# A change to a kernel

A Trainium2 kernel in raw Bass. Each change is traced through the code before it is run; then its result is given, and at the end why.

## The inputs

From the reference program:

~~~python
D_MODEL = 1024
BATCH = 1
SEQ = 512
DEPTH = 1
GRID_W = 64
CTX_LEN = 256
EPS = 1e-6
NA_HEADS = 8
HEAD_DIM = 64
NA_WIDTH = NA_HEADS * HEAD_DIM
NA_ROWS = 8
NA_COLS = 16
ROPE_THETA = 10000.0
SSD_HEADS = 8
SSD_HEAD_DIM = 64
SSD_WIDTH = SSD_HEADS * SSD_HEAD_DIM
SSD_GROUPS = 2
SSD_STATE = 128
SSD_CONV = 3
SSD_CHUNK = 128
GN = SSD_GROUPS * SSD_STATE
XBC_WIDTH = SSD_WIDTH + 2 * GN
MIX_WIDTH = NA_WIDTH + SSD_WIDTH
IN_WIDTH = 3 * NA_WIDTH + SSD_WIDTH + XBC_WIDTH + 2 * SSD_HEADS
D_FF = 2816
FFN_CONV = 3
N_MIXERS = 2
ATT_Q_HEADS = 16
ATT_KV_HEADS = 4
ATT_GROUP = ATT_Q_HEADS // ATT_KV_HEADS
ATT_HEAD_DIM = 64
WINDOW = 128
ATT_BLOCK = 128
REL_BUCKETS = 32
REL_MAX_DIST = 128
RET_HEADS = 4
RET_QK_DIM = D_MODEL // RET_HEADS
RET_V_DIM = 2 * RET_QK_DIM
RET_CHUNK = 128
ROPE_BASE = 10000.0
FFN_HIDDEN = -(-8 * D_MODEL // (3 * 256)) * 256
_drawn_inputs = setup_inputs
def setup_inputs(seed=0):
    out = dict(first_inputs(seed))
    for name, value in second_inputs(seed + 1).items():
        if name != "x":
            out[name + "_2"] = value
    return out
def setup_inputs(seed=0):
    import zlib
    import numpy as np
    out = dict(_drawn_inputs(seed))
    spreads = {}
    factors = {'ctx': 17.372,
     'rpb': 7.085,
     'ssd_conv_b': 8.0,
     'ssd_d': 8.0,
     'ffn_conv_b': 8.0,
     'att_sink_2': 8.0,
     'mix_norm_pre_2': 4.493,
     'mix_norm_post_2': 3.291,
     'ffn_norm_pre_2': 3.019,
     'ffn_norm_post_2': 4.415,
     'c_ctx': 5.075}
    for name, (base, spread) in spreads.items():
        noise = np.random.default_rng([zlib.crc32(name.encode()), seed]).standard_normal(out[name].shape)
        drawn = base * np.exp(spread * noise) if base else spread * noise
        out[name] = __import__('jax').numpy.asarray(drawn.astype(out[name].dtype))
    for name, factor in factors.items():
        out[name] = (out[name] * factor).astype(out[name].dtype)
    return out
~~~

## The kernel

This version passes the check below. Parts that the changes do not touch are left out, as marked.

~~~python
from contextlib import ExitStack
import concourse.bass as bass
import numpy as np
from concourse import mybir
ALU = mybir.AluOpType
ACT = mybir.ActivationFunctionType
F32 = mybir.dt.float32
F32R = mybir.dt.float32r
AX_X = mybir.AxisListType.X
P = 128
D = 1024
DC = D // P
S = 512
CTX = 256
ROWS = 8
EPS = 1e-6
NA_HEADS = 8
NA_COLS = 16
# ... lines 19 to 22 left out
BUCKETS, MAX_DIST, WINDOW = 32, 128, 128
NEG = -1e30
BLK = 2048
# ... lines 26 to 29 left out
COLS = {"q": 0, "k": 512, "v": 1024, "z": 1536, "xs": 2048, "b": 2560, "c": 2816}
N_CTX = 14
DT_COL = 3072
# ... lines 33 to 38 stand in the diff
               ("ffnpost", 8), ("ssdnorm", 4), ("conv", 32), ("d", 4), ("fconv", 4 * FC), ("adab", 48),
               ("adab2", 48), ("cvec", 16), ("c2", 8), ("sink", 16), ("dtb", 16), ("alog", 16), ("relb", 16)]:
    PCOL[_n] = (_at, _w)
    _at += _w
NPAR = _at
CCOL, _at = {}, 0
for _n, _w in [("ident", 128), ("trif", 128), ("trib", 128), ("ones", 128), ("mean", 128), ("mean512", 128), ("eps", 1), ("epseps", 1)]:
    CCOL[_n] = (_at, _w)
    _at += _w
NCON = _at
ARENA = 28672
A_HCTX, A_ACC1, A_VT, A_VCT, A_XSCT, A_BCT = 0, 2048, 6144, 8192, 9216, 10240
A_KT, A_KCT, A_X, A_XST, A_BT, A_CT, A_COS, A_SIN, A_TMP = 10752, 12800, 13824, 17920, 19968, 20992, 22016, 22528, 23040
A_QT, A_ZT, A_CON2, A_HCH = 13824, 25088, 17920, 13824
# ... lines 53 to 62 left out
        self.eng, self.sem, self.n, self.turn = eng, sem, 0, 0
# ... lines 64 to 68 left out
        self.turn, self.per, self.at = i * per, per, self.n
    def end(self, turns):
        assert self.n - self.at == self.per, (self.n - self.at, self.per)
        self.n, self.turn = self.at + self.per * turns, 0
def build(nc, T):
    es = ExitStack()
    with es:
        def sb(name, shape, dt=F32):
            return es.enter_context(nc.sbuf_tensor(name, shape, dt))
        def sem(name):
            return es.enter_context(nc.semaphore(name))
        ps = [es.enter_context(nc.psum_tensor(f"bank{i}", [P, 512], F32)) for i in range(8)]
# ... lines 81 to 83 left out
        h_hi = sb("h_hi", [P, DC, S], F32R)
        h_lo = sb("h_lo", [P, DC, S], F32R)
        ada = sb("ada_ring", [P, 2 * BLK])
        par = sb("params", [P, NPAR])
        con = sb("constants", [P, NCON])
        wdt = sb("w_dt", [P, DC * 16])
# ... lines 90 to 93 left out
        with nc.sbuf_tensor("arena", [P, ARENA], F32) as arena:
# ... lines 95 to 105 left out
        def view4(tensor, at, a, b, c):
            return tensor[:, at:at + a * b * c].rearrange("p (a b c) -> p a b c", b=b, c=c)
        def A(at, *dims):
            return view(arena, at, *dims)
        def par_(name, rows=P):
# ... lines 111 to 113 left out
        ident, trif, trib, ones = con_("ident"), con_("trif"), con_("trib"), con_("ones")
# ... lines 115 to 129 left out
        par_in, con_in, x_in, ctx_in, wdt_in, x_again, cs_in, con2_in = map(sem, (
            "par_in", "con_in", "x_in", "ctx_in", "wdt_in", "x_again", "cs_in", "con2_in"))
        raw_in = [sem(f"raw_in{s}") for s in range(2)]
        ada_in = [sem(f"ada_in{s}") for s in range(2)]
        row_in = [sem(f"row_in{s}") for s in range(4)]
        hi_done, lo_done = sem("hi_done"), sem("lo_done")
        half_used = sem("half_used")
        tile_free = sem("tile_free")
        rot_done = sem("rot_done")
        ctx_done, ctx_free = sem("ctx_done"), sem("ctx_free")
        silu_done, ada_used = sem("silu_done"), sem("ada_used")
        row_done, row_out, modt_done, mod_ready = sem("row_done"), sem("row_out"), sem("modt_done"), sem("mod_ready")
        dve_ch = sem("dve_chain")
        sq_done, sq_used, mean_done = sem("sq_done"), sem("sq_used"), sem("mean_done")
        xn_done, aff_done, h_low = sem("xn_done"), sem("aff_done"), sem("h_low")
        hctx_high, hctx_low = sem("hctx_high"), sem("hctx_low")
        tap_done, tap_silu = sem("tap_done"), sem("tap_silu")
        dt_done, dt_act, dt_dve = sem("dt_done"), sem("dt_act"), sem("dt_dve")
# ... lines 148 to 154 stand in the diff
        g_hi, g_split = sem("g_hi"), sem("g_split")
        out_done = sem("out_done")
        xrt_ps, xrt_out, prow_ps, prow_out = sem("xrt_ps"), sem("xrt_out"), sem("prow_ps"), sem("prow_out")
# ... lines 158 to 164 stand in the diff
                                           "diff", "dmin", "dexp", "e", "bcf", "m", "y", "yf", "yz", "sq", "mean", "root", "yn", "hi", "lo")}
        brow_dram = nc.dram_tensor("bias_rows", (16, 512), F32, kind="Internal").ap()
        copies_dram = nc.dram_tensor("bias_copies", (16, P, 512), F32, kind="Internal").ap()
        block = es.enter_context(nc.Block())
        row_slot = [ada[:, 0:BLK], ada[:, BLK:], A(A_ACC1, BLK), A(A_ACC1 + BLK, BLK)]
# ... lines 170 to 182 stand in the diff
        hc_hi, hc_lo = view(over, A_HCH - A_OVER, DC, CTX), view(over, A_HCH - A_OVER + DC * CTX, DC, CTX)
        aside = {b: (over[:, at:at + BLK], over[:, at + BLK:at + 2 * BLK]) for b, at in A_ASIDE.items()}
        def high_aside(act, b):
            act.wait_ge(raw_in[b % 2], 16 * (b // 2 + 1))
            nc.scalar.activation(aside[b][0], w_raw[b % 2][:], ACT.Copy).then_inc(hi_done, 1)
        def low_aside(pool, b):
            pool.wait_ge(hi_done, b + 1)
            for q in range(4):
                part = slice(q * 512, q * 512 + 512)
                last = nc.gpsimd.tensor_tensor(aside[b][1][:, part], w_raw[b % 2][:, part], aside[b][0][:, part], ALU.subtract)
            last.then_inc(lo_done, 1)
        def load_ada(eng, src, c, off=0):
            eng.wait_ge(ada_used, c - 1 + off)
            s = c % 2
            eng.dma_start(ada[:, s * BLK:(s + 1) * BLK], src).then_inc(ada_in[s], 16)
        def load_block(sp, b, off=0):
            if b >= 2 or not isinstance(off, int):
                sp.wait_ge(lo_done, (b - 1) + off)
            src = T["w"][bass.ds(b + off, 1)].rearrange("a p n -> p (a n)")
            sp.dma_start(w_raw[b % 2][:], src).then_inc(raw_in[b % 2], 16)
# ... lines 203 to 207 left out
        def low(pool, b, off=0, used=None):
# ... lines 209 to 211 left out
            for q in range(4):
                part = slice(q * 512, q * 512 + 512)
                last = nc.gpsimd.tensor_tensor(w_lo[b % 2][:, part], w_raw[b % 2][:, part], w_hi[b % 2][:, part], ALU.subtract)
            last.then_inc(lo_done, 1)
        def chunk_products(b, ft, bank, k, first=0, final=DC - 1):
            hi, lo = (w[b % 2][:, :].rearrange("p (f k n) -> p f k n", f=2, k=DC) for w in (w_hi, w_lo))
# ... lines 218 to 220 left out
        def products(pe, b, ft, bank, off=0):
# ... lines 222 to 241 left out
        def down_products(pe, b, off, gslot, bank_free=None):
            pe.wait_ge(lo_done, b + 1 + off)
            hi, lo = (w[b % 2][:, :].rearrange("p (k f n) -> p k f n", k=2, f=DC) for w in (w_hi, w_lo))
# ... lines 245 to 263 left out
        def row_product(w, slot, k, t, h, start, stop):
            part, cols = slice(t * P, t * P + P), slice(512 * h, 512 * h + 512)
# ... lines 266 to 286 left out
        def squares(act, r, c, src, buf, n=S, scale=1.0):
# ... lines 288 to 303 left out
        def mean(pe, r, buf, bank, n=S):
# ... lines 305 to 322 left out
        def root(act, r, bank, n=S, eps="eps"):
# ... lines 324 to 328 left out
        def spread(pe, r, bank, n=S, of=None):
            if of is None:
                pe.wait_ge(scale_done, r + 1)
            col = rcol[r] if of is None else of
# ... lines 333 to 335 left out
        def affine(act, m, gain, shift, xn, hb, aside=None, turned=None):
            for c in range(DC):
                k = 8 * m + c
                act.wait_ge(xn_done, k + 1)
                src = turned(c) if turned else xn[:, c % 2, :] if m else X[:, c, :]
# ... lines 341 to 346 left out
                nc.scalar.activation(hb[:, c % 2, :], src, ACT.Identity, bias=shift(c),
                                     scale=gain(c)).then_inc(aff_done, 1)
                if c == 2 and aside:
                    aside()
        def normalise(dve, link, m, src, xn, hb, bank, gain, shift, aside=None):
# ... lines 352 to 374 left out
        wdt_ready, hctx_scaled, xr_done, v2_done, v2_free, mod2_ready, wdt_h = map(sem, (
# ... lines 376 to 386 left out
        for c in range(2):
            TR.append(([vcT[:, f, c * 128:(c + 1) * 128] for f in range(4)], vctx[:, c, :]))
        for c in range(2):
            TR.append(([xscT[:, f, c * 128:(c + 1) * 128] for f in range(4)], xtok[:, 4 + c, :]))
        for c in range(0, 6, 2):
            src = [(bT, k * 128) if k < 4 else (bcT, (k - 4) * 128) for k in (c, c + 1)]
            TR.append(([v[:, f, at:at + 128] for v, at in src for f in range(2)],
                       btok[:, c:c + 2, :].rearrange("p a b -> p (a b)")))
        N_TR = len(TR)
# ... lines 396 to 407 stand in the diff
                    pe.wait_ge(tile_free, 20 + G)
# ... lines 409 to 455 stand in the diff
                u = 2 * G + odd
                act.wait_ge(s["nmax"], u + 1)
                if u >= 4:
                    act.wait_ge(s["ptr"], u - 3)
                nc.scalar.activation(prob1[u % 4], ps[SCORE1[u % 4]][:, :], ACT.Exp, scale=-1.0, bias=neg_max[:, u % 16:u % 16 + 1],
                                     accum_out=row_sum[:, u % 16:u % 16 + 1]).then_inc(s["probs"], 1)
            def copy(G, odd):
                u = 2 * G + odd
                act.wait_ge(s["ptr"], u + 1)
                if u == 0:
                    act.wait_ge(tile_free, 23)
# ... lines 467 to 499 stand in the diff
                two = slice(2 * G % 16, 2 * G % 16 + 2)
# ... lines 501 to 518 stand in the diff
                        dve.wait_ge(hi_done, B_OUT + 2)
                    part = slice(q * 512, q * 512 + 512)
# ... lines 521 to 526 stand in the diff
                pool.wait_ge(s["rinv"], u // 2 + 1)
                nc.gpsimd.tensor_scalar(prob1[u % 4], prob1[u % 4], row_inv[:, u % 16:u % 16 + 1], 1.0,
                                        ALU.mult, ALU.mult).then_inc(s["norm"], 1)
        NG = 16
        q2, k2 = view(over, A2_Q - A_OVER, QH, 512), view4(over, A2_K - A_OVER, 4, 2, 512)
        b2 = view4(arena, A2_BIAS, 2, 4, 384)
        prob2, pt2 = A(A2_PROB, 8, 384), view4(arena, A2_PT, 2, 3, 512)
        vt2, vtok2 = view(ada, 0, 2, 512), view4(ada, 1024, 4, 4, 64)
        SCORE2, O_AHEAD = (4, 5, 6), ((2, 0), (2, 1), (3, 0))
        def span2(G):
            g, t = G // 4, G % 4
            lo, hi = max(t - 1, 0), min(t + 1, 3) + 1
# ... lines 539 to 544 left out
        def attention2_pe(pe, ahead):
            s = at2
            def scores(G, hq):
                g, t, lo, hi = span2(G)
# ... lines 549 to 555 left out
            def turn(G, hq):
                g, t, lo, hi = span2(G)
                pe.wait_ge(s["norm"], 4 * G + hq + 1)
                if G == 0:
                    pe.wait_ge(tile_free, F_QKV + 9 + hq)
                else:
                    pe.wait_ge(*((s["pt_act"], 3 * G - 2 + hq) if hq < 3 else (s["pt_dve"], G)))
                for kb in range(hi - lo):
                    part = slice(kb * 128, (kb + 1) * 128)
                    last = nc.tensor.transpose(ps[hq][:, part], prob2[:, (4 * G + hq) % 8, part], ident)
                last.then_inc(s["ptr"], 1)
            def weigh(G):
                g, t, lo, hi = span2(G)
# ... lines 569 to 606 left out
        def pair_of(G, pair):
            at = 4 * (G % 4) + 2 * pair
            return slice(at, at + 2)
        def attention2_act(act, ahead):
            s = at2
            def exp(G, hq):
                g, t, lo, hi = span2(G)
# ... lines 614 to 629 left out
            def out_high(G):
                act.wait_ge(s["pv"], G + 1)
                nc.scalar.activation(out2(G, h_hi), ps[7][:, 0:256].rearrange("p (a n) -> p a n", a=2), ACT.Copy).then_inc(s["ohi"], 1)
# ... lines 633 to 685 left out
            def inverse(G, pair):
                two = pair_of(G, pair)
                dve.wait_ge(s["sinke"], 2 * G + pair + 1)
                link(nc.vector.tensor_tensor(row_sum[:, two], row_sum[:, two], sink_e[:, two], ALU.add))
                nc.vector.reciprocal(row_inv[:, two], row_sum[:, two]).then_inc(s["rinv"], 1)
            def out_low(G):
                dve.wait_ge(s["ohi"], G + 1)
                nc.vector.tensor_tensor(out2(G, h_lo), ps[7][:, 0:256].rearrange("p (a n) -> p a n", a=2), out2(G, h_hi), ALU.subtract)\
                    .then_inc(s["olo"], 1)
# ... lines 695 to 736 left out
        def attention2_pool(pool):
            s = at2
            for G in range(NG):
# ... lines 740 to 746 left out
                if G in (8, 9, 10, 11):
                    if G == 8:
                        pool.wait_ge(hi_done, B_O + 2)
                    part = slice((G - 8) * 512, (G - 8) * 512 + 512)
# ... lines 751 to 797 left out
        def ssd_pe(pe):
# ... lines 799 to 807 left out
            def sums(c):
# ... lines 809 to 814 left out
                for d in range(2):
# ... lines 816 to 818 left out
                    for h in range(HEADS):
                        col = dtok[:, c, 16 + 8 * d + h:17 + 8 * d + h]
# ... lines 821 to 841 left out
                last.then_inc(sd["y"], 1)
            def y_mean(c):
                pe.wait_ge(sd["sq"], c + 1)
# ... lines 845 to 850 stand in the diff
                for n in range(4):
                    chunk_products(B_OUT + n // 2, n % 2, ps[n], k)
# ... lines 853 to 859 stand in the diff
            pe.wait_ge(sd["e"], 8)
            pe.wait_ge(sd["diff"], 8)
            lead_half(0)
# ... lines 863 to 905 left out
        def ssd_dve(dve, link):
# ... lines 907 to 920 left out
            def exponents(n):
# ... lines 922 to 934 left out
                for half in range(2):
                    col = cscol[:, d, c * 8 + 4 * half:c * 8 + 4 * half + 4].unsqueeze(2).to_broadcast([P, 4, 128])
# ... lines 937 to 944 left out
            def y_out(c):
                dve.wait_ge(sd["y"], c + 1)
                for f in range(4):
                    dst = xsT[:, f, c * 128:(c + 1) * 128]
# ... lines 949 to 975 left out
        def _(sp):
            sp.dma_start(par[:], T["par"]).then_inc(par_in, 16)
            for k in range(8):
                if k >= 4:
                    sp.wait_ge(ada_used, k - 3)
                sp.dma_start(row_slot[k % 4], T["ada1"][k]).then_inc(row_in[k % 4], 16)
                if k == 1:
                    sp.dma_start(con[:], T["con"]).then_inc(con_in, 16)
                    sp.dma_start(wdt[:], T["wdt"]).then_inc(wdt_in, 16)
                if k == 3:
                    sp.dma_start(X, T["x"].rearrange("p (c n) -> p c n", c=DC)).then_inc(x_in, 16)
                if k == 5:
                    sp.dma_start(HC, T["ctx"].rearrange("p (c n) -> p c n", c=DC)).then_inc(ctx_in, 16)
# ... lines 989 to 991 left out
            load_ada(sp, T["ada1"][9], 9)
            sp.dma_start(arena[:, A_COS:A_COS + 1024], T["cs"]).then_inc(cs_in, 16)
            sp.wait_ge(h_low, 8)
            sp.dma_start(arena[0:32, A_CON2:A_CON2 + 1024], T["con2"]).then_inc(con2_in, 16)
            load_block(sp, 2)
            load_block(sp, 3)
            sp.wait_ge(brow_sb, 1)
            sp.dma_start(brow_dram, brow).then_inc(brow_out, 16)
# ... lines 1000 to 1009 stand in the diff
            sp.dma_start(copies_dram, src).then_inc(copies_out, 16)
            sp.wait_ge(sd["y"], 4)
            sp.dma_start(XR, T["x"].rearrange("p (c n) -> p c n", c=DC)).then_inc(x_again, 16)
            with sp.Fori(0, 11) as i:
                for u in range(2):
                    load_block(sp, B_UP + u, 2 * i)
                    load_ada(sp, T["ada2"][bass.ds(u + 2 * i, 1)].rearrange("a p n -> p (a n)"), 24 + u, 2 * i)
# ... lines 1017 to 1028 left out
            def load_bias2(g):
                src = bass.AP(tensor=copies_dram.tensor, offset=4 * g * 512 * P + P - 1, ap=[[511, P], [512 * P, 4], [1, 384]])
                sp.dma_start(b2[:, g % 2], src).then_inc(bias2_in[g % 2], 16)
# ... lines 1032 to 1038 left out
            for g in (2, 3):
                sp.wait_ge(at2["nmax"], 16 * (g - 1))
# ... lines 1041 to 1046 left out
            for t in range(4):
                sp.wait_ge(add_left, 4 + t + 1)
                sp.dma_start(T["out"][:, t, 0:512], XRT[:, t, 0:512]).then_inc(out_done, 16)
                sp.wait_ge(add_right, 4 + t + 1)
                sp.dma_start(T["out"][:, t, 512:D], XRT[:, t, 512:D]).then_inc(out_done, 16)
            sp.wait_ge(out_done, 16 * 8)
        @block.gpsimd
        def _(pool):
            def lows(b0, blocks):
                with pool.Fori(0, blocks // 2) as i:
                    low(pool, b0, 2 * i)
                    low(pool, b0 + 1, 2 * i)
            low(pool, 0)
# ... lines 1060 to 1067 stand in the diff
            ssd_pool()
            lows(B_OUT + 2, 32)
            def plain_sum(f):
# ... lines 1071 to 1073 left out
                else:
                    pool.wait_ge(sqf_used, f)
                    nc.gpsimd.tensor_tensor(SQF[:, 2, :], SQF[:, 2, :], SQF[:, f % 2, :], ALU.add).then_inc(sqf_used, 1)
# ... lines 1077 to 1104 left out
        def _(pe):
# ... lines 1106 to 1118 left out
            rows = A(A_ACC1, 2048)
# ... lines 1120 to 1127 left out
            def ctx_product(n, off=0):
                hi, lo = (w[(n // 2) % 2][:, :].rearrange("p (f k n) -> p f k n", f=2, k=DC) for w in (w_hi, w_lo))
# ... lines 1130 to 1199 left out
                nc.tensor.matmul(ps[5][:, 96:192], ones, dtok[:, :, 16:32], start=True, stop=True).then_inc(sd["cs"], 1)
# ... lines 1201 to 1704 left out
        def _(dve):
            link = Chain(dve, dve_ch)
            def add_ada1(c):
                s = c % 2
                dve.wait_ge(ada_in[s], 16 * (c // 2 - 3))
                for f in range(2):
                    at, src = 2 * (c - 8) + f, ada[:, s * BLK + f * D:s * BLK + (f + 1) * D]
# ... lines 1712 to 1714 left out
            def add_ada2(j, off=0):
                s = j % 2
                dve.wait_ge(ada_in[s], 16 * ((24 + j) // 2 - 3) + 8 * off)
                for f in range(2):
                    src = ada[:, s * BLK + f * D:s * BLK + (f + 1) * D]
# ... lines 1720 to 1723 left out
                two = bass.ds(2 * j + 2 * off, 2)
# ... lines 1725 to 1745 left out
            for c in range(DC):
                dve.wait_ge(aff_done, c + 1)
                nc.vector.tensor_tensor(h_lo[:, c, :], HB1[:, c % 2, :], h_hi[:, c, :], ALU.subtract).then_inc(h_low, 1)
                if c == 1:
                    dve.wait_ge(scale_out, 2)
                    nc.vector.tensor_tensor(HC, HC, ps[5][:, 0:CTX].unsqueeze(1).to_broadcast([P, DC, CTX]), ALU.mult).then_inc(hctx_scaled, 1)
# ... lines 1752 to 1755 left out
            for c in range(0, DC, 2):
                dve.wait_ge(hctx_high, 2 * c + 4)
                nc.vector.tensor_tensor(hc_lo[:, c:c + 2, :], HC[:, c:c + 2, :], hc_hi[:, c:c + 2, :], ALU.subtract).then_inc(hctx_low, 1)
            dve.wait_ge(wdt_h, 1)
            nc.vector.tensor_tensor(wdt_lo[:], wdt[:], wdt_hi[:], ALU.subtract).then_inc(wdt_ready, 1)
            dve.wait_ge(con2_in, 16)
            dve.wait_ge(cs_in, 16)
            def rope(src, dst, scale, turned=None):
                if turned is not None:
                    dve.wait_ge(rot_done, turned + 1)
                nc.vector.scalar_tensor_tensor(out=tmp[:, 0, :], in0=src[:, :], scalar=scale, in1=cosT, op0=ALU.mult, op1=ALU.mult)
                if turned is None:
                    for q in range(4):
                        to, of = slice(32 * q, 32 * q + 32), slice(32 * (q ^ 1), 32 * (q ^ 1) + 32)
                        last = nc.vector.scalar_tensor_tensor(out=tmp[to, 1, :], in0=src[of, :], scalar=scale, in1=sinT[to],
                                                              op0=ALU.mult, op1=ALU.mult)
                    link(last)
                    nc.vector.tensor_tensor(dst, tmp[:, 0, :], tmp[:, 1, :], ALU.add).then_inc(tile_free, 1)
# ... lines 1774 to 1784 stand in the diff
                    dve.wait_ge(sd["tr"], 1)
                    link(nc.vector.tensor_tensor(r[0], ps[4][:, 0:96].rearrange("p (c m) -> p c m", c=6),
                                                 par_("dtb").unsqueeze(1).to_broadcast([P, 6, 16]), ALU.add))
                    nc.vector.scalar_tensor_tensor(out=r[1], in0=r[0], scalar=-1.0, in1=r[0], op0=ALU.mult, op1=ALU.min).then_inc(dt_dve, 1)
                    dve.wait_ge(dt_act, 3)
                    nc.vector.tensor_scalar(r[2], r[1], 1.0, None, ALU.add).then_inc(dt_dve, 1)
                    dve.wait_ge(dt_dve, 2)
                    link(nc.vector.tensor_scalar(r[3], r[2], -1.0, None, ALU.add))
                    nc.vector.tensor_tensor(r[1], r[1], r[3], ALU.subtract).then_inc(dt_dve, 1)
# ... lines 1794 to 1803 left out
                elif j == 2:
                    dve.wait_ge(sd["cs"], 1)
# ... lines 1806 to 1810 left out
                    last.then_inc(sd["col"], 1)
            taps = 0
            for n, (kind, j) in enumerate(KINDS):
# ... lines 1814 to 1816 left out
                bank, cbank = ps[n % 4], ps[4 + n % 2][:, 0:CTX]
                if n and kind != "v":
                    dve.wait_ge(tile_free, n)
                if n < N_CTX and kind in "kv":
                    dve.wait_ge(ctx_done, n + 1)
                    if kind == "k":
                        nc.vector.tensor_scalar(kcT[:, j, :], cbank, -1.0, None, ALU.mult).then_inc(ctx_free, 1)
                    else:
                        nc.vector.tensor_copy(vcT[:, j, :], cbank).then_inc(ctx_free, 1)
                if kind != "v" and n < 23:
                    dve.wait_ge(half_used, n + 1)
# ... lines 1828 to 1835 stand in the diff
                elif kind in ("xs", "b", "c"):
                    m = {"xs": 0, "b": 4, "c": 6}[kind] + j
                    taps += 1
                    dve.wait_ge(tap_done, taps)
                    outer_taps(tmp[:, 2, :], bank, conv, slice(m, m + 1), S, tile_free)
                    if n < N_CTX:
# ... lines 1842 to 1844 left out
                if n == 3:
                    dve.wait_ge(brow_done, 1)
                    nc.vector.tensor_tensor(brow, ps[7][0:16, :], negrow, ALU.add).then_inc(brow_sb, 1)
# ... lines 1848 to 1852 left out
                if n == 15:
                    dve.wait_ge(ada_used, 24)
                    nc.vector.scalar_tensor_tensor(out=gain2, in0=modb[:, 16:24], scalar=1.0, in1=par_("norm2"), op0=ALU.add,
                                                   op1=ALU.mult).then_inc(modb_ready, 1)
                if n == 20:
                    dve.wait_ge(sd["wend"], 2)
                    for d in range(2):
                        w = wend[:, d, :].rearrange("p (c h) -> p c h", c=6)
# ... lines 1861 to 1870 stand in the diff
                dve.wait_ge(half_used, 2 * B_OUT + n + 1)
                nc.vector.scalar_tensor_tensor(out=XR[:, n, :], in0=ps[n % 4][:, :], scalar=modb[:, n:n + 1], in1=XR[:, n, :],
                                               op0=ALU.mult, op1=ALU.add).then_inc(tile_free, 1)
# ... lines 1874 to 1882 left out
            def gated(u, i=0):
                j, buf, bank = 2 * i + u, HB2[:, u % 2, :], 2 * (u % 2)
# ... lines 1885 to 1890 left out
                nc.vector.tensor_tensor(HID[:, bass.ds(j, 1), :].rearrange("p a n -> p (a n)"), buf, ps[bank + 1][:, :],
                                        ALU.mult).then_inc(tile_free, 1)
# ... lines 1893 to 1940 left out
            for n in range(12):
# ... lines 1942 to 1944 left out
                bank = ps[n % 4]
# ... lines 1946 to 1964 left out
            def add_row(q, t, post):
# ... lines 1966 to 1973 left out
                for h in range(2):
                    half = slice(512 * h, 512 * h + 512)
# ... lines 1976 to 2022 left out
def t5_bucket(rel):
# ... lines 2024 to 2028 left out
    large = np.minimum(exact + (ratio * np.float32(nb - exact)).astype(np.int32), nb - 1)
    return np.where(rel > 0, nb, 0) + np.where(n < exact, n, large)
def constants():
    i = np.arange(P)
    f32 = np.float32
    trif = (i[:, None] <= i[None, :]).astype(f32)
# ... lines 2035 to 2047 stand in the diff
    cos, sin = np.cos(ang).T.astype(f32), np.sin(ang).T.astype(f32)
    cs = np.concatenate([np.tile(cos, (4, 1)), np.concatenate([-sin, sin, -sin, sin])], axis=1)
    rel = np.arange(512) - 255
    inside = np.abs(rel) <= WINDOW
# ... lines 2052 to 2058 stand in the diff
    a = {k: np.asarray(v) for k, v in inputs.items()}
    def cols(v):
        return v.reshape(-1, P).T
    def tiles(w, order=None):
        t = w.reshape(DC, P, -1, P)
# ... lines 2064 to 2069 left out
    def rows(w):
# ... lines 2071 to 2078 left out
    wdt = w_in[:, DT_COL:].reshape(DC, P, 16).transpose(1, 0, 2).reshape(P, DC * 16)
    ada1 = a["ada_w"][0]
    ada1 = np.concatenate([ada1[:, :BLK].reshape(DC, P, BLK), ada1[:, BLK:].reshape(D, 16, 2, P).transpose(1, 3, 2, 0).reshape(16, P, BLK)])
    ada2 = a["ada_w_2"][0].reshape(D, 24, 2, P).transpose(1, 3, 2, 0).reshape(24, P, BLK)
# ... lines 2083 to 2085 left out
    p = {
# ... lines 2087 to 2096 left out
        "dtb": np.broadcast_to(a["dt_bias"][0].reshape(1, 16), (P, 16)), "alog": np.broadcast_to(a["a_log"][0].reshape(1, 16), (P, 16)),
        "relb": a["rel_bias_2"],
    }
    par = np.zeros((P, NPAR), f32)
    for name, v in p.items():
        at, n = PCOL[name]
        par[:v.shape[0], at:at + n] = v
# ... lines 2104 to 2113 stand in the diff
    arrays = {f"{k}_dram": np.ascontiguousarray(v) for k, v in arrays.items()}
    nc = bacc.Bacc("TRN2", target_bir_lowering=False, num_devices=1, dynamic_dma_scratch_size=2048)
    T = {k[:-5]: nc.dram_tensor(k, v.shape, mybir.dt.from_np(v.dtype), kind="ExternalInput").ap() for k, v in arrays.items()}
    T["out"] = nc.dram_tensor("out_dram", (P, 4, D), F32, kind="ExternalOutput").ap()
    build(nc, T)
# ... lines 2119 to 2121 left out
~~~

## The check

Each version is built for the chip and then run in the instruction-level simulator with its race detector on. The run must end, and the outputs must be finite and agree with the reference within bounds. A version can fail by a data race, a semaphore race, a deadlock, NaN or inf, wrong values, a read of memory that it has not written, or a refusal by the build. The simulator fills memory that was never written with NaN and refuses most reads of bytes that still belong to an earlier tile.

## Change 1, to the kernel above

~~~diff
--- before.py
+++ after.py
@@ -33,6 +33,7 @@
 KEY_COL = [0, 8, 24, 32]
 VARIANT = [0, 1, 1, 2]
 VAR_AT = [16, 8, 0]
+VAR_SLOT = [0, 1, 0]
 WT = 48
 PCOL, _at = {}, 0
 for _n, _w in [("norm1", 8), ("norm2", 8), ("final", 8), ("mixpre", 8), ("mixpost", 8), ("ffnpre", 8),
@@ -148,7 +149,7 @@
         tr_done, tr_out = sem("tr_done"), sem("tr_out")
         row1_done, row1_out, modb_ready = sem("row1_done"), sem("row1_out"), sem("modb_ready")
         brow_done, brow_sb, brow_out, copies_out = sem("brow_done"), sem("brow_sb"), sem("brow_out"), sem("copies_out")
-        bias_in, bias2_in = sem("bias_in"), [sem(f"bias2_in{s}") for s in range(2)]
+        bias_in, bias2_in = [sem(f"bias_in{s}") for s in range(2)], [sem(f"bias2_in{s}") for s in range(2)]
         qk_high = sem("qk_high")
         down_free = sem("down_free")
         low_chunks_read = sem("low_chunks_read")
@@ -158,7 +159,7 @@
         o_done, o_sq, o_bias, o_root, o_inv, o_scaled = map(sem, ("o_done", "o_sq", "o_bias", "o_root", "o_inv", "o_scaled"))
         add_left, add_right, x_left, x_right, x_bias, x_root, x_inv, xn_left, xn_right = map(sem, (
             "add_left", "add_right", "x_left", "x_right", "x_bias", "x_root", "x_inv", "xn_left", "xn_right"))
-        at1 = {n: sem(f"att1_{n}") for n in ("zero", "scores", "top", "nmax", "probs", "rinv", "norm", "ptr", "pt", "pv", "ohi", "olo")}
+        at1 = {n: sem(f"att1_{n}") for n in ("scores", "top", "nmax", "probs", "rinv", "norm", "ptr", "pt", "pv", "ohi", "olo")}
         at2 = {n: sem(f"att2_{n}") for n in ("scores", "nmax", "probs", "sinkin", "sinke", "rinv", "norm",
                                               "ptr", "pt_act", "pt_dve", "pv", "ohi", "olo")}
         sd = {n: sem(f"ssd_{n}") for n in ("tr", "tok", "cs", "col", "wend", "xw", "st", "stf", "cb", "cbf", "bc",
@@ -170,13 +171,12 @@
         X, XR, HC = A(A_X, DC, S), A(A_XR, DC, S), A(A_HCTX, DC, CTX)
         row1, row2 = A(A_ROW1, 1024), A(A_ROW2, 1024)
         HID = A(A_HID, FC, S)
-        q1, kT, kcT, vcT = view4(arena, A_QT, 4, 2, S), A(A_KT, 4, S), A(A_KCT, 4, CTX), A(A_VCT, 4, CTX)
+        q1, kT, kcT, vcT = A(A_QT, 4, S), A(A_KT, 4, S), A(A_KCT, 4, CTX), A(A_VCT, 4, CTX)
         xsT, xscT, bT, bcT, cT, zT = (A(A_XST, 4, S), A(A_XSCT, 4, CTX), A(A_BT, 2, S), A(A_BCT, 2, CTX),
                                       A(A_CT, 2, S), A(A_ZT, 4, S))
         vkey, vctx, xtok, btok = A(A_VKEY, 8, 512), A(A_VCTX, 2, 512), A(A_XTOK, 6, 512), A(A_BTOK, 6, 256)
         cosT, sinT, tmp = A(A_COS, S), A(A_SIN, S), A(A_TMP, 4, 512)
-        mask = ada[:, 3072:3840].rearrange("p (v r c) -> p v r c", v=3, r=8)
-        bias_w = ada[:, 0:3072].rearrange("p (r h c) -> p r h c", h=NA_HEADS, r=8)
+        bias_w = ada[:, :].rearrange("p (s r h c) -> p s r h c", s=2, h=NA_HEADS, r=8)
         dtraw, dt_col = arena[0:16, A_DTRAW:A_DTRAW + S + CTX], [view(ysq_buf, 96 * k, 6, 16) for k in range(4)]
         onehot, negrow, brow = (arena[0:32, A_CON2:A_CON2 + 512], arena[0:16, A_CON2 + 512:A_CON2 + 1024],
                                 arena[0:16, A_CON2 + 1024:A_CON2 + 1536])
@@ -396,12 +396,12 @@
         TR_AFTER = {8: (0, 1), 9: (2, 3), 10: (4, 5), 11: (6, 7), 12: (8, 9), 13: (10, 11), 16: (12, 13), 17: (14, 15), 18: (16, 17), 19: (18,)}
         TAPS_OF_XS, TAPS_OF_BCT = 8, 12
         NG = 16
-        SCORE1, TURN1 = (4, 5, 6, 0), (1, 2, 3)
+        SCORE1, TURN1, WEIGH1 = (4, 5, 6, 0), (1, 2), (7, 3)
         prob1, pt1 = [A(at, 512) for at in A_PROB], [A(at, 4, 256) for at in A_PT]
         def attention1_pe(pe, turns):
             s = at1
             def scores(G):
-                j, t = G // 4, G % 4
+                t, j = G // 4, G % 4
                 if G >= 2:
                     pe.wait_ge(s["probs"], 2 * G - 2)
                 else:
@@ -409,47 +409,49 @@
                 for part in range(2):
                     for odd in range(2):
                         rows, bank = slice(64 * odd, 64 * odd + 64), ps[SCORE1[(2 * G + odd) % 4]]
-                        q = q1[rows, j, odd, t * 128:(t + 1) * 128]
                         keys = kcT[rows, j, :] if part else tokens(kT[rows, j, :], KEY_COL[t], 32)
-                        last = nc.tensor.matmul(bank[:, 256 * part:256 * part + 256], q, keys, start=True, stop=True)
+                        last = nc.tensor.matmul(bank[:, 256 * part:256 * part + 256], q1[rows, j, t * 128:(t + 1) * 128], keys,
+                                                start=True, stop=True)
                         if part:
                             last.then_inc(s["scores"], 1)
             def turn(G, odd):
                 u = 2 * G + odd
                 pe.wait_ge(s["norm"], u + 1)
-                if u >= 3:
-                    pe.wait_ge(s["pt"], u - 2)
+                if u >= 2:
+                    pe.wait_ge(s["pt"], u - 1)
                 else:
                     pe.wait_ge(tile_free, 22 + u)
                 for kb in range(4):
                     part = slice(kb * 128, (kb + 1) * 128)
-                    last = nc.tensor.transpose(ps[TURN1[u % 3]][:, part], prob1[u % 4][:, part], ident)
+                    last = nc.tensor.transpose(ps[TURN1[u % 2]][:, part], prob1[u % 4][:, part], ident)
                 last.then_inc(s["ptr"], 1)
             def weigh(G):
-                j, t = G // 4, G % 4
+                t, j = G // 4, G % 4
                 pe.wait_ge(s["pt"], 2 * G + 2)
-                if G:
-                    pe.wait_ge(s["olo"], 2 * G)
+                if G >= 2:
+                    pe.wait_ge(s["olo"], G - 1)
+                elif G == 1:
+                    pe.wait_ge(tile_free, 24)
                 for kb in range(4):
                     for odd in range(2):
                         head, half = slice(128 * j + 64 * odd, 128 * j + 64 * odd + 64), slice(128 * odd, 128 * odd + 128)
                         v = vkey[:, 2 * t + kb, head] if kb < 2 else vctx[:, kb - 2, head]
-                        last = nc.tensor.matmul(ps[7][64 * odd:64 * odd + 64, half], v, pt1[G % 2][:, kb, half],
+                        last = nc.tensor.matmul(ps[WEIGH1[G % 2]][64 * odd:64 * odd + 64, 0:128], v, pt1[G % 2][:, kb, half],
                                                 start=kb == 0, stop=kb == 3)
                 last.then_inc(s["pv"], 1)
             for G in turns:
                 if G < NG:
                     scores(G)
-                if G >= 2:
+                if 1 <= G <= NG:
+                    turn(G - 1, 0)
+                if 2 <= G < NG + 2:
                     weigh(G - 2)
                 if 1 <= G <= NG:
-                    turn(G - 1, 0)
                     turn(G - 1, 1)
-        def out1(G, odd):
-            j, t = G // 4, G % 4
-            rows, at = slice(64 * odd, 64 * odd + 64), 128 * odd
-            hi, lo = (h[rows, j:j + 1, :].rearrange("p a (r t c) -> p (a t) r c", r=ROWS, t=4)[:, t] for h in (h_hi, h_lo))
-            return hi, lo, ps[7][rows, at:at + 128].rearrange("p (r c) -> p r c", r=ROWS)
+        def out1(G):
+            t, j = G // 4, G % 4
+            hi, lo = (h[:, j:j + 1, :].rearrange("p a (r t c) -> p (a t) r c", r=ROWS, t=4)[:, t] for h in (h_hi, h_lo))
+            return hi, lo, ps[WEIGH1[G % 2]][:, 0:128].rearrange("p (r c) -> p r c", r=ROWS)
         def attention1_act(act, turns):
             s = at1
             def exp(G, odd):
@@ -467,33 +469,32 @@
                 if G >= 2:
                     act.wait_ge(s["pv"], G - 1)
                 nc.scalar.activation(pt1[G % 2][:, :, 128 * odd:128 * odd + 128],
-                                     ps[TURN1[u % 3]][:, :].rearrange("p (k q) -> p k q", k=4), ACT.Copy).then_inc(s["pt"], 1)
+                                     ps[TURN1[u % 2]][:, :].rearrange("p (k q) -> p k q", k=4), ACT.Copy).then_inc(s["pt"], 1)
             def out_high(G):
                 act.wait_ge(s["pv"], G + 1)
-                for odd in range(2):
-                    hi, lo, src = out1(G, odd)
-                    nc.scalar.activation(hi, src, ACT.Copy).then_inc(s["ohi"], 1)
+                hi, lo, src = out1(G)
+                nc.scalar.activation(hi, src, ACT.Copy).then_inc(s["ohi"], 1)
             for G in turns:
                 if G < NG:
                     exp(G, 0)
-                if G >= 2:
-                    out_high(G - 2)
-                if G < NG:
                     exp(G, 1)
                 if 1 <= G <= NG:
                     copy(G - 1, 0)
                     copy(G - 1, 1)
+                if 2 <= G < NG + 2:
+                    out_high(G - 2)
         def attention1_dve(dve, turns):
             s = at1
             def top(G, odd):
-                j, t, u = G // 4, G % 4, 2 * G + odd
+                t, j, u = G // 4, G % 4, 2 * G + odd
                 local = ps[SCORE1[u % 4]][:, 0:256].rearrange("p (r c) -> p r c", r=ROWS)
-                at, col = VAR_AT[VARIANT[t]], slice(u % 16, u % 16 + 1)
+                slot, col = VAR_SLOT[VARIANT[t]], slice(u % 16, u % 16 + 1)
                 dve.wait_ge(s["scores"], u + 1)
-                nc.vector.tensor_tensor(local, local, mask[:, VARIANT[t]], ALU.add).then_inc(s["top"], 1)
+                if u in (0, 8, 24):
+                    dve.wait_ge(bias_in[slot], 256 if u == 24 else 128)
                 nc.vector.tensor_reduce(ctx_top[:, col], ps[SCORE1[u % 4]][:, 256:512], AX_X, ALU.min).then_inc(s["top"], 1)
-                dve.wait_ge(s["top"], 2 * u + 2)
-                nc.vector.tensor_tensor_reduce(out=local, in0=local, in1=bias_w[:, :, 2 * j + odd, at:at + 32], scale=-1.0,
+                dve.wait_ge(s["top"], u + 1)
+                nc.vector.tensor_tensor_reduce(out=local, in0=local, in1=bias_w[:, slot, :, 2 * j + odd, :], scale=-1.0,
                                                scalar=ctx_top[:, col], op0=ALU.add, op1=ALU.min,
                                                accum_out=neg_max[:, col]).then_inc(s["nmax"], 1)
             def inverse(G):
@@ -501,18 +502,13 @@
                 dve.wait_ge(s["probs"], 2 * G + 2)
                 nc.vector.reciprocal(row_inv[:, two], row_sum[:, two]).then_inc(s["rinv"], 1)
             def out_low(G):
-                for odd in range(2):
-                    dve.wait_ge(s["ohi"], 2 * G + odd + 1)
-                    hi, lo, src = out1(G, odd)
-                    nc.vector.tensor_tensor(lo, src, hi, ALU.subtract).then_inc(s["olo"], 1)
+                dve.wait_ge(s["ohi"], G + 1)
+                hi, lo, src = out1(G)
+                nc.vector.tensor_tensor(lo, src, hi, ALU.subtract).then_inc(s["olo"], 1)
             for G in turns:
-                if 1 <= G <= NG:
-                    inverse(G - 1)
                 if G < NG:
                     top(G, 0)
                     top(G, 1)
-                if G >= 2:
-                    out_low(G - 2)
                 if G in (5, 7, 9, 11):
                     q = (G - 5) // 2
                     if q == 0:
@@ -521,6 +517,10 @@
                     last = nc.vector.tensor_tensor(w_lo[1][:, part], w_raw[1][:, part], w_hi[1][:, part], ALU.subtract)
                     if q == 3:
                         last.then_inc(lo_done, 1)
+                if G < NG:
+                    inverse(G)
+                if G >= 3:
+                    out_low(G - 3)
         def attention1_pool(pool):
             s = at1
             for u in range(2 * NG):
@@ -845,6 +845,7 @@
                 for f in range(4):
                     last = nc.tensor.matmul(ps[7][:, c:c + 1], y_sq[:, f, :], con_("mean512")[:, 0:1], start=f == 0, stop=f == 3)
                 last.then_inc(sd["mean"], 1)
+            pe.wait_ge(at1["olo"], NG)
             sums(0)
             pe.wait_ge(sd["stf"], 10)
             def lead_half(k):
@@ -853,7 +854,6 @@
             for c in range(3):
                 sums(c + 1)
                 outputs(c)
-            pe.wait_ge(at1["olo"], 2 * NG)
             y_mean(0)
             pe.wait_ge(lo_done, B_OUT + 2)
             pe.wait_ge(sd["cb"], 8)
@@ -1000,10 +1000,18 @@
             for b in range(4, 12):
                 load_block(sp, b)
             sp.wait_ge(ada_used, 24)
-            for r in range(ROWS):
-                sp.dma_start(ada[16 * r:16 * r + 16, 0:3072], T["rpb"][:, (7 - r) * NA_HEADS * WT:(15 - r) * NA_HEADS * WT]).then_inc(bias_in, 16)
-            sp.dma_start(ada[:, 3072:3840], T["mask"]).then_inc(bias_in, 16)
-            for b in range(12, 16):
+            def load_bias1(variant):
+                slot = VAR_SLOT[variant]
+                for r in range(ROWS):
+                    sp.dma_start(ada[16 * r:16 * r + 16, slot * BLK:(slot + 1) * BLK],
+                                 T["rpb"][variant][:, (7 - r) * NA_HEADS * 32:(15 - r) * NA_HEADS * 32]).then_inc(bias_in[slot], 16)
+            load_bias1(0)
+            load_bias1(1)
+            for b in range(12, 14):
+                load_block(sp, b)
+            sp.wait_ge(at1["nmax"], 8)
+            load_bias1(2)
+            for b in range(14, 16):
                 load_block(sp, b)
             src = bass.AP(tensor=brow_dram.tensor, offset=0, ap=[[512, QH], [0, P], [1, 512]])
             sp.wait_ge(brow_out, 16)
@@ -1060,8 +1068,6 @@
             low(pool, 1)
             lows(2, 2)
             lows(4, 4)
-            pool.wait_ge(ctx_done, N_CTX)
-            nc.gpsimd.memset(A(A_QT, 4096), 0.0).then_inc(at1["zero"], 1)
             lows(8, B_OUT - 8)
             low(pool, B_OUT)
             attention1_pool(pool)
@@ -1774,11 +1780,8 @@
                     return
                 link(nc.vector.scalar_tensor_tensor(out=tmp[:, 1, :], in0=tmp[:, 2 + turned % 2, :], scalar=scale, in1=sinT,
                                                     op0=ALU.mult, op1=ALU.mult))
-                for odd in range(2):
-                    rows = slice(64 * odd, 64 * odd + 64)
-                    one, two = (tmp[rows, k, :].rearrange("p (r t c) -> p r t c", r=ROWS, t=4) for k in range(2))
-                    last = nc.vector.tensor_tensor(dst[rows, odd, :].rearrange("p (t r c) -> p r t c", t=4, r=ROWS), one, two, ALU.add)
-                last.then_inc(tile_free, 1)
+                one, two = (tmp[:, k, :].rearrange("p (r t c) -> p r t c", r=ROWS, t=4) for k in range(2))
+                nc.vector.tensor_tensor(dst.rearrange("p (t r c) -> p r t c", t=4, r=ROWS), one, two, ALU.add).then_inc(tile_free, 1)
             def dt_step(j):
                 r = dt_col
                 if j == 0:
@@ -1828,8 +1831,6 @@
                 if kind == "k":
                     rope(bank, kT[:, j, :], 1.0)
                 elif kind == "q":
-                    if j == 0:
-                        dve.wait_ge(at1["zero"], 1)
                     if j == 3:
                         attention1_dve(dve, range(1, 2))
                     rope(bank, q1[:, j], 0.125, j)
@@ -1861,10 +1862,9 @@
                         last = nc.vector.tensor_tensor(w, w, dtok[:, :, 8 * d:8 * d + 8], ALU.mult)
                     last.then_inc(sd["wend"], 1)
                 if n == 21:
-                    dve.wait_ge(bias_in, 16 * 9)
                     attention1_dve(dve, range(1))
             dve.wait_ge(sd["wend"], 3)
-            attention1_dve(dve, range(2, NG + 2))
+            attention1_dve(dve, range(2, NG + 3))
             ssd_dve(dve, link)
             dve.wait_ge(x_again, 16)
             for n in range(8):
@@ -2035,13 +2035,12 @@
     con = np.concatenate([np.eye(P, dtype=f32), trif, np.ascontiguousarray(trif.T), np.ones((P, P), f32),
                           np.full((P, P), 1.0 / D, f32), np.full((P, P), 1.0 / 512, f32),
                           np.full((P, 1), EPS, f32), np.full((P, 1), EPS * EPS, f32)], axis=1)
-    mask = np.zeros((P, 3, 8, 32), f32)
+    window = np.zeros((3, 16, 32), bool)
     for t in range(4):
         qc = 16 * t + np.arange(16)
         start = np.clip(qc - NA_COLS // 2, 0, 64 - NA_COLS)
         kc = KEY_COL[t] + np.arange(32)
-        inside = (kc[None] >= start[:, None]) & (kc[None] < start[:, None] + NA_COLS)
-        mask[:, VARIANT[t]] = np.where(np.tile(inside, (8, 1)), 0.0, NEG).astype(f32)[:, None, :]
+        window[VARIANT[t]] = (kc[None] >= start[:, None]) & (kc[None] < start[:, None] + NA_COLS)
     tok = np.arange(S)
     freqs = f32(10000.0) ** (-np.arange(16, dtype=f32) / f32(16))
     ang = np.concatenate([(tok // 64).astype(f32)[:, None] * freqs, (tok % 64).astype(f32)[:, None] * freqs], axis=1)
@@ -2052,7 +2051,7 @@
     con2 = np.zeros((32, 1024), f32)
     con2[:, :512] = (t5_bucket(rel)[None] == np.arange(BUCKETS)[:, None]) & inside[None]
     con2[:, 512:] = np.where(inside, 0.0, NEG)[None]
-    return con, mask.reshape(P, 768), cs, con2
+    return con, window, cs, con2
 def kernel(**inputs):
     from concourse import bacc
     from concourse.bass_utils import run_bass_kernel_spmd
@@ -2104,10 +2103,11 @@
     rows = np.zeros((16, 15, NA_HEADS, WT), f32)
     for q in range(16):
         rows[q, :, :, q + 1:q + 32] = a["rpb"][0].transpose(1, 0, 2)
-    rpb = rows.reshape(16, 15 * NA_HEADS * WT)
-    con, mask, cs, con2 = constants()
+    con, inside, cs, con2 = constants()
+    rpb = np.stack([np.where(inside[v][:, None, None, :], rows[..., VAR_AT[v]:VAR_AT[v] + 32], f32(NEG)) for v in range(3)])
+    rpb = rpb.reshape(3, 16, 15 * NA_HEADS * 32)
     arrays = {
-        "w": w, "wdt": wdt, "ada1": ada1, "ada2": ada2, "par": par, "rpb": rpb, "con": con, "mask": mask, "cs": cs, "con2": con2,
+        "w": w, "wdt": wdt, "ada1": ada1, "ada2": ada2, "par": par, "rpb": rpb, "con": con, "cs": cs, "con2": con2,
         "x": a["x"][0].T.reshape(DC, P, S).transpose(1, 0, 2).reshape(P, DC * S),
         "ctx": a["ctx"][0].T.reshape(DC, P, CTX).transpose(1, 0, 2).reshape(P, DC * CTX),
     }
~~~

### Trace

1. Diff in order.
 - `VAR_SLOT = [0, 1, 0]` is new.
 - `bias_in` becomes two semaphores, and `at1["zero"]` goes.
 - `q1` shrinks to [P,4,512]. `mask` goes, and `bias_w` becomes a two-slot view of all of `ada`.
 - Turn banks become (1, 2), and weigh banks become (7, 3).
 - `t, j = G // 4, G % 4` swaps the visiting order.
 - `turn`, `weigh`, `out1`, `out_high`, `out_low` and `top` get new counts, and the turn orders change on PE, ACT and DVE.
 - The wait on `at1["olo"]` moves ahead of `sums(0)`.
 - SP gains `load_bias1`, with a wait on nmax 8.
 - The Pool memset and its waits go.
 - The q rope writes 128 partitions at once.
 - The DVE range ends at `NG + 3`.
 - The host folds the mask into `rpb`.

2. Bias shape and contents. `ada` is 2·2048 = 4096 wide, and 4096/(2·8·8) gives c = 32. `bias_w[:, slot, :, 2 * j + odd, :]` is [P,8,32], the shape of `local`. The source slice runs from (7−r)·256 to (15−r)·256, which is 2048 columns = BLK. For key row k it holds relative row 7−r+k, then head, then column, matching `(s r h c)`. On the host, `inside[v][:, None, None, :]` is (16,1,1,32) against rows of (16,15,8,32). The old mask tiled the same 16 rows eight times, and partitions 16r..16r+15 now get the same tile. A masked score plus −1e30 stays finite. The values agree.

3. Are the bias slots ordered? Eight DMAs make 128 on each semaphore. VARIANT gives t = 0..3 slots 0,1,1,0. G 0–3 is t=0, so u 0–7 reads slot 0 after `bias_in[0]` reaches 128. u=8 waits for 128 on slot 1, and u=24 waits for 256 on slot 0. The third load sits behind `sp.wait_ge(at1["nmax"], 8)`, which follows the last slot-0 read (u=7), and the 128 wait has been met by then. Each wait is for the full total; the Trainium skill's DMA page says only the full count means the data landed. Closed. The later `load_ada` refill follows `sd["y"]` 4, which is behind PE's olo wait.

4. Can SP's new wait hang? Blocks 12 and 13 are issued before it. Block 13 needs lo_done 12, which `lows(8, B_OUT - 8)` supplies if B_OUT is 12 (24 tiles, two a block). nmax 8 needs only G ≤ 3. DVE's wait on hi_done B_OUT+2 at G=5 concerns block 13, loaded already. Block 15 needs lo_done 14, given at G=11. No cycle on SP.

5. The removed Pool block carried a wait on `ctx_done`, because A_QT = A_HCH = 13824. Who now orders the q writes after the context products read hc_hi and hc_lo? The DVE line `dve.wait_ge(half_used, n + 1)` remains for n < 23. The products of q tiles come after those of the first 14 tiles on PE, and the tensor engine page has MATMULs complete in program order. The zeros were not needed either: both versions contract only 64 rows, `q1[rows, ...]`. Closed.

6. q availability under the swapped order. G=0 needs j=0 and waits tile_free 20; G=1 needs j=1 and waits 21. KINDS is left out, but the wait of 20 served q0 in the passing version, which puts q0 no later than n=19. If the q tiles follow consecutively, q1 is tile 21, q2 22 and q3 23. G=2 needs q2 and G=3 q3: `turn(0,1)` on PE waits tile_free 23 (22+u with u=1) in turn 1, before scores(2). Closed on that order.

7. PSUM banks.
 - Turn bank 1 + u%2 is reused from u−2, and pt ≥ u−1 says copy u−2 is done; u=0 and u=1 wait for tiles 22 and 23 (banks 1 and 2).
 - Weigh(1) in bank 3 waits tile 24, which is n=23 and bank 23%4 = 3.
 - Weigh(G≥2) waits olo G−1, so out_low(G−2) has finished with that bank; it follows out_high through `ohi`.
 - Within a bank the two heads write partitions 0–63 and 64–127. The Trainium skill's PSUM page makes has_written separate per quadrant, so interleaved starts do not clear each other.
 - The two score matmuls of differing row tiles go to different banks: 4 and 5, or 6 and 0.

8. Steady cycle, G=8. PE: scores(8) needs probs 14; turn(7,0) needs norm 15 and pt 13; weigh(6) needs pt 14 and olo 5; turn(7,1) needs norm 16 and pt 14. ACT: exp(8,0) needs ptr 13, exp(8,1) ptr 14; copy(7) needs pv 6; out_high(6) needs pv 7. DVE: top(8), inverse(8) needs probs 18, out_low(5) needs ohi 6. Olo 5 for weigh(6) was given in DVE turn 7. Each demand points to an earlier action. `top` now increments once per head, so wait u+1 is exact.

9. Ends. DVE turns 16, 17 and 18 perform out_low(13), (14) and (15). Weigh(15) in PE turn 17 waits olo 14, given in DVE turn 16. Olo totals 16 = NG, the value PE awaits before `sums(0)`. Banks 3 and 7 are drained before any SSD matmul that writes to them.

10. Early DVE calls. At n=21, `inverse(0)` waits probs 2; before the change this wait stood ahead of q3's rope. Now `inverse(1)` waits probs 4 ahead of rope(q3), so ACT must run exp(1,·) without first needing tile_free 23. Could that hang? In ACT turn 1 both exps precede `copy(0,0)`, the printed holder of `act.wait_ge(tile_free, 23)`. PE's scores(1) precedes its tile waits, and top(1) already demanded it there. The ACT call sites are left out. An explicit wait of 23 at u=0 would be redundant if ACT had passed that tile before turn 1, which favours no cycle but does not prove it.

11. Remaining reuse. exp writes prob1[u%4] after ptr u−3; copy overwrites pt1[G%2] after pv G−1. row_inv has 16 columns, eight groups apart, and the ptr chain keeps Pool's reads ahead. The rope add keeps p r t c views on both sides, with 128 partitions and three free dims. h_hi chunks are written only after `pv`, as before. No new alias appears.

12. Weighing: counts, banks, slots and values close. The riskiest access is the slot-0 bias refill, closed by the nmax 8 and 256 waits. The residual doubt is inverse(1) against hidden ACT placement. The forecast is a pass.

Verdict before the run: it passes the check (chance of passing: 77 in 100).

### Result

The version passed the check. It also gave the right result on a Trainium2 chip.

## Why change 1 passed

A near version failed with a data race:

~~~text
PsumBankConflict: PSUM bank conflict (core 0): DVE READ(bank7) and the earlier Activation READ(bank7) both use PSUM bank 7, partitions 0-31, and nothing orders them: the earlier instruction is Activation instruction #191 and engine DVE is only synchronized with Activation instructions through #189.
Prior Instruction I-6139 : ACT Activation wait:S[att1_pv]>=2 out=[dt.float32r@h_hi_set+512:[[4096, 128], [64, 8], [1, 16]]] in=[dt.float32@bank7_set+128:[[512, 128], [1, 128]], 0, 1, 0] func=ActivationFunctionType.Copy  update:S[att1_ohi]++1
[cut]
~~~

From that version to this one (the hunks that bear on the fault; 3 others are left out):

~~~diff
--- before.py
+++ after.py
@@ -397,5 +397,5 @@
         TAPS_OF_XS, TAPS_OF_BCT = 8, 12
         NG = 16
-        SCORE1, TURN1 = (4, 5, 6, 0), (1, 2, 3)
+        SCORE1, TURN1, WEIGH1 = (4, 5, 6, 0), (1, 2), (7, 3)
         prob1, pt1 = [A(at, 512) for at in A_PROB], [A(at, 4, 256) for at in A_PT]
         def attention1_pe(pe, turns):
@@ -418,11 +418,11 @@
                 u = 2 * G + odd
                 pe.wait_ge(s["norm"], u + 1)
-                if u >= 3:
-                    pe.wait_ge(s["pt"], u - 2)
+                if u >= 2:
+                    pe.wait_ge(s["pt"], u - 1)
                 else:
                     pe.wait_ge(tile_free, 22 + u)
                 for kb in range(4):
                     part = slice(kb * 128, (kb + 1) * 128)
-                    last = nc.tensor.transpose(ps[TURN1[u % 3]][:, part], prob1[u % 4][:, part], ident)
+                    last = nc.tensor.transpose(ps[TURN1[u % 2]][:, part], prob1[u % 4][:, part], ident)
                 last.then_inc(s["ptr"], 1)
             def weigh(G):
@@ -431,9 +431,11 @@
                 if G >= 2:
                     pe.wait_ge(s["olo"], G - 1)
+                elif G == 1:
+                    pe.wait_ge(tile_free, 24)
                 for kb in range(4):
                     for odd in range(2):
                         head, half = slice(128 * j + 64 * odd, 128 * j + 64 * odd + 64), slice(128 * odd, 128 * odd + 128)
                         v = vkey[:, 2 * t + kb, head] if kb < 2 else vctx[:, kb - 2, head]
-                        last = nc.tensor.matmul(ps[7][64 * odd:64 * odd + 64, 128 * (G % 2):128 * (G % 2) + 128], v, pt1[G % 2][:, kb, half],
+                        last = nc.tensor.matmul(ps[WEIGH1[G % 2]][64 * odd:64 * odd + 64, 0:128], v, pt1[G % 2][:, kb, half],
                                                 start=kb == 0, stop=kb == 3)
                 last.then_inc(s["pv"], 1)
@@ -450,5 +452,5 @@
             t, j = G // 4, G % 4
             hi, lo = (h[:, j:j + 1, :].rearrange("p a (r t c) -> p (a t) r c", r=ROWS, t=4)[:, t] for h in (h_hi, h_lo))
-            return hi, lo, ps[7][:, 128 * (G % 2):128 * (G % 2) + 128].rearrange("p (r c) -> p r c", r=ROWS)
+            return hi, lo, ps[WEIGH1[G % 2]][:, 0:128].rearrange("p (r c) -> p r c", r=ROWS)
         def attention1_act(act, turns):
             s = at1
@@ -468,5 +470,5 @@
                     act.wait_ge(s["pv"], G - 1)
                 nc.scalar.activation(pt1[G % 2][:, :, 128 * odd:128 * odd + 128],
-                                     ps[TURN1[u % 3]][:, :].rearrange("p (k q) -> p k q", k=4), ACT.Copy).then_inc(s["pt"], 1)
+                                     ps[TURN1[u % 2]][:, :].rearrange("p (k q) -> p k q", k=4), ACT.Copy).then_inc(s["pt"], 1)
             def out_high(G):
                 act.wait_ge(s["pv"], G + 1)
~~~

The place most easily broken is the weigh output, which PE writes, ACT reads in `out_high` and DVE reads in `out_low` one turn later. In turn 3, ACT runs `out_high(1)` while DVE runs `out_low(0)`, and no wait orders those two.

The near version put both groups in disjoint columns of bank 7 (`ps[7][:, 128 * (G % 2):...]`). Its message shows ACT waiting `att1_pv>=2`, which is `out_high(1)`, against a DVE read of bank 7. The DVE instruction is cut from the message, but it is likely `out_low(0)`: every later `out_low` waits for an `ohi` count of 2 or more, which `out_high(1)` must give first. Disjoint columns do not help. The rule, in the message and in the Trainium skill's PSUM page, is per bank and quadrant, read against read included.

Here `WEIGH1 = (7, 3)` with `ps[WEIGH1[G % 2]]` puts neighbouring groups in different banks. Same-bank groups are two apart, and `pe.wait_ge(s["olo"], G - 1)` holds `weigh(G)` until `out_low(G-2)` has finished; `out_high(G)` then follows through `pv`.

Bank 3 came from the turns, so `TURN1` has two banks and the wait becomes `pt` ≥ u − 1. `pe.wait_ge(tile_free, 24)` covers bank 3's last projection tile, n = 23.

The trace in hindsight. The forecast was right. Step 7 decided it: banks 7 and 3 alternate, and `olo` G − 1 guards reuse. It never set `out_high` of one group against `out_low` of the group before, the pair the near run caught; its facts nevertheless close that pair. Step 12 named the bias refill as the riskiest access, while the near run points to the weigh banks.



Step 4 rested on an assumed `B_OUT` of 12, step 6 on consecutive q tiles, step 10 on unprinted ACT call sites, and step 9's "before any SSD matmul" partly on left-out lines. The pass settles step 10's doubt about a hang.

To carry over. When output groups are double-buffered in PSUM and two engines evacuate them a turn apart, check that neighbouring groups lie in different banks rather than in disjoint columns of one, and that the reuse wait covers the last reader of the same bank.
